# A change to a kernel

A Trainium2 kernel in raw Bass. Each change is traced through the code before it is run; then its result is given, and at the end why.

## The inputs

From the reference program:

~~~python
D_MODEL = 2048
BATCH = 1
SEQ = 256
DEPTH = 1
CHUNK = 64
Q_BLOCK = 128
D_PLE = 256
EPS = 1e-6
POOL_WIDTH = D_MODEL // 2
POOL_WINDOWS = (2, 4, 8, 16)
POOL_GROUPS = len(POOL_WINDOWS)
POOL_GROUP_WIDTH = POOL_WIDTH // POOL_GROUPS
V_HEAD = 128
MLA_HEADS = (D_MODEL // 2) // V_HEAD
MLA_WIDTH = MLA_HEADS * V_HEAD
QK_NOPE = 128
QK_ROPE = 64
QK_HEAD = QK_NOPE + QK_ROPE
Q_LORA = 512
KV_LORA = 512
ROPE_THETA = 10000.0
MIX_WIDTH = POOL_WIDTH + MLA_WIDTH
IN_COLS = POOL_WIDTH + Q_LORA + KV_LORA + QK_ROPE
PEER_HEADS = 8
PEER_NKEYS = 128
PEER_EXPERTS = PEER_NKEYS * PEER_NKEYS
PEER_DKEY = 256
PEER_HALF = PEER_DKEY // 2
PEER_TOPK = 16
PEER_TOK_BLOCK = 128
N_ATT_HEADS = 8
HEAD_DIM = 128
ATT_WIDTH = N_ATT_HEADS * HEAD_DIM
MOBA_BLOCK = 256
MOBA_TOPK = 3
Q_CHUNK = 128
N_SGU_GROUPS = 8
SGU_GROUP_DIM = 128
SGU_WIDTH = N_SGU_GROUPS * SGU_GROUP_DIM
SGU_CHUNK = 128
IN_WIDTH = 4 * ATT_WIDTH + 3 * SGU_WIDTH + 2 * D_MODEL
NEG_INF = -1e30
def setup_inputs(seed=0):
    out = dict(first_inputs(seed))
    for name, value in second_inputs(seed + 1).items():
        if name != "x":
            out[name + "_2"] = value
    return out
def setup_inputs(seed=0):
    import zlib
    import numpy as np
    out = dict(_drawn_inputs(seed))
    spreads = {}
    factors = {'mix_norm_gain': 3.028,
     'q_lat_gain': 8.0,
     'kv_lat_gain': 6.671,
     'q_norm_gain': 8.0,
     'k_norm_gain': 7.377,
     'ple_norm_gain': 193.078,
     'norm_g_2': 8.0,
     'q_norm_g_2': 34.932,
     'k_norm_g_2': 90.876,
     'sgu_norm_g_2': 24.292,
     'b_spatial_2': 9.861,
     'ffn_norm_gain': 4.114}
    for name, (base, spread) in spreads.items():
        noise = np.random.default_rng([zlib.crc32(name.encode()), seed]).standard_normal(out[name].shape)
        drawn = base * np.exp(spread * noise) if base else spread * noise
        out[name] = __import__('jax').numpy.asarray(drawn.astype(out[name].dtype))
    for name, factor in factors.items():
        out[name] = (out[name] * factor).astype(out[name].dtype)
    return out
~~~

## The kernel

This version passes the check below. Parts that the changes do not touch are left out, as marked.

~~~python
from contextlib import ExitStack
import numpy as np
import concourse.bass as bass
from concourse import mybir
F32, F32R = mybir.dt.float32, mybir.dt.float32r
I32, U32 = mybir.dt.int32, mybir.dt.uint32
ALU, ACT = mybir.AluOpType, mybir.ActivationFunctionType
AX = mybir.AxisListType.X
S = 256
NT = 2
D = 2048
DK = 16
EPS = 1e-6
POOL_W, POOL_WINDOWS = 1024, (2, 4, 8, 16)
NH, QN, QR, LORA = 8, 128, 64, 512
# ... lines 16 to 19 left out
CW = 2048
NC = 512
RAW = 4
# ... lines 23 to 38 stand in the diff
KEYS = 41
C_IN, C_ROPE, C_POOL, C_UQ, C_UKV, C_OUT, C_KEYS, C_PQ, C_PROJ, C_GATE, C_IN2, C_MERGE, C_OUT2, CHUNKS = (
# ... lines 41 to 46 stand in the diff
               ("b_spatial", 8), ("q_nope", 1), ("k_nope", 1)):
# ... lines 48 to 57 left out
SIGNALS = (
    "hi_done", "lo_done", "used", "evac0", "evac1", "consts",
    "turned", "turned_hi", "turned_lo", "squared", "mean_ok", "root_ok", "rstd_ok", "angle_ok", "sin_ok",
    "lat_T", "lat_hi", "lat_lo", "lat_sq", "lat_mean", "lat_root",
    "pool_mm", "pool_hi", "pool_lo", "ypool_mm", "ypool_hi", "ypool_lo",
# ... lines 63 to 69 stand in the diff
    "pv2_mm", "pv2_out", "att_T", "att_hi", "att_lo", "ws_ok",
    "gelu_ok", "sgu_sq", "sgu_ok", "silu_b", "sgu_mm", "sgu_out", "sgu_gated", "sgu_T", "sgu_hi", "sgu_lo",
    "merged_ok", "v_step",
    "load_x", "load_cols", "load_rows", "load_pos", "load_pool_op", "load_p", "load_ffn", "load_ws", "load_out",
)
def build(nc, x, cols, rows, positions, ffn_gain, pool_op, p_t, w_spatial_t, weights, expert_u, expert_v, out):
    with ExitStack() as ctx:
        def sb(name, shape, dt=F32):
            return ctx.enter_context(nc.sbuf_tensor(name, shape, dt))
        def placed():
            return -(-nc.sbuf_base // 32) * 32
        def over(name, base, at, shape, dt=F32R):
            return nc.alloc_sbuf_tensor_at(name, [128] + shape, dt, offset=base + 4 * at)
# ... lines 83 to 89 stand in the diff
        xT_at = placed()
        xT = sb("xT", [128, 2, DK * S], F32R)
        h = sb("h", [128, NT, D])
        W_at = placed()
        W = sb("W", [128, 20736])
        colv = sb("colv", [128, N_COLS])
        rowv = sb("rowv", [128, N_ROWS])
        ident = sb("ident", [128, 128])
# ... lines 98 to 101 left out
        st = sb("st", [128, 96])
        idx = sb("idx", [128, NT, 128], I32)
        gate = sb("gate", [128, NT, 128])
        act = sb("act", [128, NT, 128])
        ps = ctx.enter_context(nc.psum_tensor("ps", [128, 8, 512], F32))
        def w(at, *shape):
            n = int(np.prod(shape))
            v = W[:, at:at + n]
            if len(shape) == 2:
                v = v.rearrange("p (a b) -> p a b", a=shape[0])
            elif len(shape) == 3:
                v = v.rearrange("p (a b c) -> p a b c", a=shape[0], b=shape[1])
            return v
        def row(name, n):
            return rowv[:, ROWS[name]:ROWS[name] + n]
        def heads(ap, n):
            return ap.rearrange("p (h d) -> p h d", h=n)
        def per_head(ap, n, d):
            return ap.unsqueeze(2).broadcast_to([128, n, d])
        def per_dim(ap, n, d):
            return ap.unsqueeze(1).broadcast_to([128, n, d])
        def two(ap, g):
            return ap[:, 2 * g:2 * g + 2, :].rearrange("p k s -> p (k s)")
# ... lines 125 to 137 left out
        KH, KL = over("KH", W_at, 16384, [CW]), over("KL", W_at, 18432, [CW])
        xn = w(0, NT, D)
# ... lines 140 to 155 stand in the diff
        wsT = W[:, 18432:18432 + AW]
        q2T, k2T = W[:, 14336:16384], W[:, 16384:18432]
# ... lines 158 to 165 left out
        def split_into(c):
            return (KH[:, :], KL[:, :]) if c == C_KEYS else (whi[:, c % SPL, :], wlo[:, c % SPL, :])
        def banks_of(b):
            return 2 * (b % 2)
        def evac_of(b):
            return sem[f"evac{b % 2}"], b // 2 + 1
        class Topk:
            def __init__(self, nh, at):
# ... lines 174 to 185 left out
                self.part_f = [piece(16) for _ in range(2)]
                self.e_f = [piece(16) for _ in range(2)]
                self.best_u, self.top_u = best_u.bitcast(U32), top_u.bitcast(U32)
# ... lines 189 to 201 stand in the diff
            g.affine_select(out=ident[:, :], in_=tmp[:, 0:128], compare_op=ALU.is_equal, fill=0.0, base=0,
# ... lines 203 to 207 left out
                            pattern=[[-1, 128]], channel_multiplier=1).then_inc(sem["consts"], 1)
# ... lines 209 to 238 stand in the diff
        def tensor_program(pe):
            def matmul3(o, a, b, start, stop):
# ... lines 241 to 247 stand in the diff
                pe.wait_ge(sem["lo_done"], c + 1)
                hi, lo = whi[:, c % SPL, :], wlo[:, c % SPL, :]
                nk = 4 if cols_n == NC else DK
                for k in range(nk):
                    for t in range(NT):
# ... lines 253 to 259 stand in the diff
                for qn in range(n_q):
                    block_step(b, c + qn, qn, n_q, **kw)
            def turn(bank, src, g, signal):
                for k in range(2):
                    for t in range(NT):
                        m = pe.transpose(ps[:, bank, (2 * k + t) * 128:(2 * k + t + 1) * 128], src(t, 2 * g + k), ident[:, :])
                m.then_inc(signal, 1)
            def h_of(t, k):
                return h[:, t, k * 128:(k + 1) * 128]
            def entry(e, part, src=h_of):
                for g in (2 * part, 2 * part + 1):
                    if g >= 4:
                        pe.wait_ge(sem["turned_lo"], 8 * e + g - 3)
                    turn(4 + g % 4, src, g, sem["turned"])
# ... lines 274 to 292 left out
            pe.wait_ge(sem["squared"], 2)
# ... lines 294 to 308 left out
            pe.wait_ge(sem["lo_done"], C_POOL + 1)
# ... lines 310 to 321 left out
            pe.transpose(ps[:, 4, 0:128], ident[:, :], ident[:, :]).then_inc(sem["used"], 1)
# ... lines 323 to 383 left out
            for n in range(4):
                block_step(B_OUT + n, C_OUT + 8 + 2 * n, 0, 2, q0=8)
                if n:
                    pe.wait_ge(evac_of(B_OUT + n - 1)[0], evac_of(B_OUT + n - 1)[1])
                    entry(E_FFN, n - 1)
                block_step(B_OUT + n, C_OUT + 9 + 2 * n, 1, 2, q0=8)
            pe.wait_ge(sem["lo_done"], C_KEYS + 1)
            pe.wait_ge(sem["turned_lo"], 8 * E_FFN + 5)
            pe.transpose(ps[:, 4, 0:128], ident[:, :], ident[:, :]).then_inc(sem["used"], 1)
            def query_step(i):
                if i == 0:
                    entry_ready(E_FFN, 0)
                if i < 3:
# ... lines 397 to 435 stand in the diff
                    b = B_PROJ + 2 * c + n
                    pe.wait_ge(evac_of(b - 2)[0], evac_of(b - 2)[1])
                    for t in range(NT):
                        for k in range(2):
                            cs = slice((n * 2 + k) * NC, (n * 2 + k + 1) * NC)
# ... lines 441 to 462 stand in the diff
            entry(E_PLE, 1)
            for n in range(4):
                for qn in range(4):
# ... lines 466 to 470 left out
                    if n == 3 and qn in (1, 2, 3):
                        if qn == 1:
                            pe.wait_ge(sem["squared"], 6)
# ... lines 474 to 597 left out
        def scalar_program(a):
# ... lines 599 to 608 stand in the diff
                    bank = ps[:, 4 + g % 4, :]
                    a.wait_ge(sem["turned"], 8 * e + g + 1)
                    if GAINS[e] is None:
                        a.activation(two(xh, g), bank, ACT.Copy).then_inc(sem["turned_hi"], 1)
# ... lines 613 to 617 left out
            def square_rows(e, t):
                if t == 0:
                    a.wait_ge(sem["turned_lo"], 8 * e + 8)
                if t:
                    a.wait_ge(sem["squared"], 2 * e + 1)
                a.activation(junk, h[:, t, :], ACT.Square, accum_out=st[:, RSTD + t:RSTD + t + 1]).then_inc(sem["squared"], 1)
# ... lines 624 to 649 left out
            a.wait_ge(sem["used"], C_ROPE + 1)
# ... lines 651 to 701 left out
            a.wait_ge(sem["used"], C_OUT)
            for (dst, g, gain), n in zip(puts, (2, 4, 6, 8, 10, 12)):
                a.wait_ge(sem["head_T"], n)
                s = 1.0 if gain is None else colv[:, gain:gain + 1]
                a.activation(dst[:, g * 512:(g + 1) * 512], ps[:, 4 + g % 4, :], ACT.Copy, scale=s).then_inc(sem["head_put_a"], 1)
# ... lines 707 to 715 left out
            for k in range(0, NH, 2):
                a.wait_ge(sem["prob_T"], k + 1)
                a.activation(pT[:, k, :], ps[:, 4 + k % 4, 0:384], ACT.Copy).then_inc(sem["prob_put_a"], 1)
            a.wait_ge(sem["used"], C_UKV + 4)
            for g in range(NH // 2):
                a.wait_ge(sem["pv_mm"], g + 1)
                a.activation(two(xh[:, 8:16, :], g), ps[:, 6 + g % 2, :], ACT.Copy).then_inc(sem["pv_hi"], 1)
            for n in range(4):
                split(34 + 2 * n)
                if n:
# ... lines 726 to 732 stand in the diff
                if i == 1:
                    entry(E_FFN, 3, C_KEYS + 1)
                    square_rows(E_FFN, 0)
                if i == 2:
                    square_rows(E_FFN, 1)
# ... lines 738 to 812 stand in the diff
                a.wait_ge(sem["used"], last + 1)
# ... lines 814 to 817 left out
                m.then_inc(evac_of(b)[0], 1)
# ... lines 819 to 923 left out
            for n in range(4):
# ... lines 925 to 930 left out
                a.wait_ge(*evac_of(B_OUT2 + n))
                for t in range(NT):
                    a.dma_start(out[t * 128:(t + 1) * 128, n * NC:(n + 1) * NC], h[:, t, n * NC:(n + 1) * NC]).then_inc(sem["load_out"], 16)
            a.wait_ge(sem["load_out"], 16 * 4 * NT)
        def vector_program(v):
            steps = [0]
            def own(ins):
                ins.then_inc(sem["v_step"], 1)
                steps[0] += 1
                return steps[0]
            def settled(n=None):
                v.wait_ge(sem["v_step"], n or steps[0])
# ... lines 943 to 949 stand in the diff
                    v.wait_ge(sem["turned_hi"], 8 * e + g + 1)
                    if GAINS[e] is None:
                        v.tensor_tensor(two(xl, g), bank, two(xh, g).bitcast(F32), ALU.subtract).then_inc(sem["turned_lo"], 1)
# ... lines 953 to 958 left out
            def row_rstd(e):
                ss = st[:, RSTD:RSTD + NT]
                v.wait_ge(sem["squared"], 2 * e + 2)
                v.tensor_scalar(ss, ss, 1.0 / D, EPS, ALU.mult, ALU.add).then_inc(sem["mean_ok"], 1)
                v.wait_ge(sem["root_ok"], e + 1)
                v.reciprocal(ss, ss).then_inc(sem["rstd_ok"], 1)
                v.wait_ge(sem["rstd_ok"], e + 1)
            def scaled_out(b, c, dst, scale, cols_n=NC):
                v.wait_ge(sem["used"], c + 1)
                for t in range(NT):
                    m = v.tensor_scalar(dst(t), ps[:, banks_of(b) + t, 0:cols_n], st[:, scale + t:scale + t + 1], None, ALU.mult)
                m.then_inc(evac_of(b)[0], 1)
            def residual_in(b, c, at):
                v.wait_ge(sem["used"], c + 1)
# ... lines 973 to 975 left out
            def angles():
# ... lines 977 to 980 left out
                ang, turns = tmp[:, 256:320].rearrange("p (t f) -> p t f", t=NT), tmp[:, 320:384].rearrange("p (t f) -> p t f", t=NT)
# ... lines 982 to 1135 left out
            for t in range(NT):
# ... lines 1137 to 1140 left out
                v.tensor_tensor(prob[t], prob[t], per_head(sums, NH, (t + 1) * 128), ALU.mult).then_inc(sem["prob_ok"], 1)
# ... lines 1142 to 1144 left out
            for g in range(NH // 2):
                v.wait_ge(sem["pv_hi"], g + 1)
                v.tensor_tensor(two(xl[:, 8:16, :], g), ps[:, 6 + g % 2, :], two(xh[:, 8:16, :], g).bitcast(F32),
                                ALU.subtract).then_inc(sem["pv_lo"], 1)
# ... lines 1149 to 1155 left out
            def query_step(i):
                split(43 + i)
                if i == 1:
                    entry(E_FFN, 3)
                if i == 3:
                    row_rstd(E_FFN)
# ... lines 1162 to 1168 stand in the diff
            v.wait_ge(sem["load_ffn"], 16)
# ... lines 1170 to 1177 stand in the diff
                        lambda s_, o, i: v.max_index(i[:, 0:8], o[:, 0:8], s_),
# ... lines 1179 to 1190 left out
            def best_experts(tk, best, best_f, idx_out, gate_out, between, signal):
# ... lines 1192 to 1205 left out
                for j in range(2):
# ... lines 1207 to 1214 left out
                    own(v.tensor_reduce(tk.e_f[j].rearrange("p h a -> p (h a)"), cand.rearrange("p h a b -> p (h a) b"), AX, ALU.add))
                settled()
                own(v.scalar_tensor_tensor(tk.e_f[0], tk.e_f[0], float(NKEYS), tk.e_f[1], ALU.mult, ALU.add))
# ... lines 1218 to 1254 stand in the diff
            best1_fv = best1_f.rearrange("p (n a b) -> p n a b", n=NH, a=2)
            def keys_later(n):
                best_keys(one_head, s1[:, n * 256:(n + 1) * 256].rearrange("p (h a b) -> p h a b", h=1, a=2),
                          best1v[:, n:n + 1], best1_fv[:, n:n + 1], nothing)
# ... lines 1259 to 1331 stand in the diff
                peer_in(1, 0, b)
            entry(E_PLE, 0)
            entry(E_PLE, 1)
            for n in range(4):
# ... lines 1336 to 1344 left out
                cs = slice(n * NC, (n + 1) * NC)
                v.wait_ge(*evac_of(B_GATE + n))
# ... lines 1347 to 1417 left out
            def merge_step(n, i):
                c, b = C_MERGE + 12 * n + i, B_MERGE + 4 * n
                cs = slice(n * NC, (n + 1) * NC)
                split(c + 1)
                if i == 5:
                    v.wait_ge(sem["used"], c + 1)
# ... lines 1424 to 1428 left out
                    v.wait_ge(sem["used"], c + 1)
# ... lines 1430 to 1486 left out
def kernel(**inputs):
# ... lines 1488 to 1502 left out
    weights = np.concatenate([blocks_of(w_in[:, :D]), rope[None], pool, blocks_of(a["w_uq"]), blocks_of(a["w_ukv"]),
# ... lines 1504 to 1514 left out
    for g, win in enumerate(POOL_WINDOWS):
        for t in range(S):
            lo = max(0, t - win + 1)
            pool_op[lo:t + 1, g, t] = f32(1) / f32(t + 1 - lo)
            pool_op[t, g, t] -= f32(1)
    arrays = dict(
        x=a["x"][0], cols=cols, rows=rows, positions=a["positions"].reshape(NT, 128).T, ffn_gain=a["ffn_norm_gain"][None],
        pool_op=pool_op.reshape(NT, 128, 4 * S).transpose(1, 0, 2).reshape(128, NT * 4 * S),
        p_t=a["p"][0, 0].T.reshape(2, 128, S).transpose(1, 0, 2).reshape(128, 2 * S),
        w_spatial_t=a["w_spatial_2"].transpose(2, 0, 1).reshape(128, 8 * 128),
        weights=weights, expert_u=a["expert_u"], expert_v=a["expert_v"])
# ... lines 1526 to 1532 left out
~~~

## The check

Each version is built for the chip and then run in the instruction-level simulator with its race detector on. The run must end, and the outputs must be finite and agree with the reference within bounds. A version can fail by a data race, a semaphore race, a deadlock, NaN or inf, wrong values, a read of memory that it has not written, or a refusal by the build. The simulator fills memory that was never written with NaN and refuses most reads of bytes that still belong to an earlier tile.

## Change 1, to the kernel above

~~~diff
--- before.py
+++ after.py
@@ -23,16 +23,27 @@
 SPL = 2
 GR = 8
 UNITS = 16
-LAG = 2
+LAG = 1
 DIAGS = 8
 TAIL = UNITS - LAG
-ROW_ORDER = [(kind, unit, j) for p in range(UNITS) for j in range(16) for kind, unit in (("u", p + LAG), ("v", p)) if unit < UNITS]
+ROW_ORDER = ([("u", unit, j) for unit in range(LAG) for j in range(16)]
+             + [(kind, unit, j) for p in range(UNITS) for j in range(16) for kind, unit in (("u", p + LAG), ("v", p)) if unit < UNITS])
 ROW_AT = {what: n for n, what in enumerate(ROW_ORDER)}
-EARLY = 2
-SCHEDULE = (["d", "", "", "d", "", "", "", "d", "", "d", "", "s", "s"],
-            ["dr", "r", "dr", "r", "r", "dr", "r", "dr", "r", "r", "sr", "r", "s"],
-            ["dr", "r", "dr", "r", "r", "dr", "r", "dr", "r", "r", "sr", "r", "s"],
-            ["p"] + ["r"] * 12)
+FEW_ROWS = 48
+LAST_ROWS = 16
+SCHEDULE = (["d", "", "", "d", "", "", "", "d", "", "d", "", "", ""],
+            ["rw", "r", "rd", "r", "rd", "r", "rd", "rr", "rd", "rr", "r", "rr", "r"],
+            ["rw", "r", "r", "ro", "r", "rs", "r", "rr", "r", "rr", "r", "rr", "r"],
+            ["rw", "r", "r", "ro", "r", "r", "r", "rr", "r", "rr", "r", "rr", "r"])
+def slot_of_row(n):
+    if n < FEW_ROWS:
+        return n % 4
+    if n >= len(ROW_ORDER) - LAST_ROWS:
+        return (0, 1, 4, 5, 6, 7)[n % 6]
+    return n % GR
+SLOT_OF = [slot_of_row(n) for n in range(len(ROW_ORDER))]
+ROW_ROUND = [SLOT_OF[:n + 1].count(SLOT_OF[n]) for n in range(len(ROW_ORDER))]
+ROW_BEFORE = [max((m for m in range(n) if SLOT_OF[m] == SLOT_OF[n]), default=None) for n in range(len(ROW_ORDER))]
 NEG = -1e30
 Z_W = D + QR
 RSTD = 0
@@ -41,6 +52,10 @@
     0, 16, 17, 18, 21, 25, 41, 42, 58, 60, 76, 132, 180, 196)
 B_IN, B_ROPE, B_UQ, B_UKV, B_POOL, B_OUT, B_PQ, B_PROJ, B_GATE, B_IN2, B_MERGE, B_OUT2 = (
     0, 4, 5, 8, 12, 16, 20, 24, 28, 32, 46, 62)
+TWO_RAW = range(C_PQ + 6, C_GATE + 2)
+RAW_OF = [c % 2 if c in TWO_RAW else c % RAW for c in range(CHUNKS)]
+RAW_ROUND = [RAW_OF[:c + 1].count(RAW_OF[c]) for c in range(CHUNKS)]
+RAW_BEFORE = [max((b for b in range(c) if RAW_OF[b] == RAW_OF[c]), default=None) for c in range(CHUNKS)]
 E_MIX, E_FFN, E_PLE, E_NORM2, E_MERGED = range(5)
 COLS, _at = {}, 0
 for _n, _w in (("mix", 16), ("ffn", 16), ("ple", 16), ("norm2", 16), ("pool_scale", 8), ("q_lat", 4), ("kv_lat", 4),
@@ -63,7 +78,7 @@
     "head_sq", "head_mean", "head_root", "heads_ok", "head_T", "head_put_v", "head_put_a",
     "score_mm", "score_masked", "score_max", "score_exp", "prob_ok", "prob_T", "prob_put_v", "prob_put_a",
     "pv_mm", "pv_hi", "pv_lo",
-    "proj_mm", "query_T", "query_hi", "query_lo", "query_mm", "query_out", "pT_hi", "pT_lo", "chosen", "early_used",
+    "proj_mm", "query_T", "query_hi", "query_lo", "query_mm", "query_out", "pT_hi", "pT_lo", "chosen",
     "idx1_ok", "u_used", "v_used", "tail_used", "gate_in", "gate_exp", "act_ok", "w_ok", "diag_ok", "peer_in", "emb_ok",
     "grp_sq", "grp_mean", "grp_root", "grp_ok", "silu_a", "head2_T", "head2_put_v", "head2_put_a",
     "score2_mm", "score2_masked", "score2_max", "score2_exp", "prob2_ok", "prob2_T", "prob2_put_v", "prob2_put_a",
@@ -83,7 +98,6 @@
         sem = {n: ctx.enter_context(nc.semaphore(n)) for n in SIGNALS}
         landed = [ctx.enter_context(nc.semaphore(f"landed{r}")) for r in range(RAW)]
         row_in = [ctx.enter_context(nc.semaphore(f"row_in{r}")) for r in range(GR)]
-        early_in = [ctx.enter_context(nc.semaphore(f"early_in{r}")) for r in range(2)]
         raw = sb("raw", [128, RAW, CW])
         whi = sb("whi", [128, SPL, CW], F32R)
         wlo = sb("wlo", [128, SPL, CW], F32R)
@@ -140,16 +154,15 @@
         ffn_row = W[:, 14336:14336 + D]
         qb = w(4096, NT, NC)
         qh, ql = over("qh", W_at, 6144, [4, S]), over("ql", W_at, 7168, [4, S])
-        s0 = [W[:, 5120:5120 + NC], W[:, 8192:8192 + NC]]
+        s0 = [W[:, 5120:5120 + NC], W[:, 5632:5632 + NC]]
         s1 = W[:, 12288:12288 + D]
-        pTs = w(10752, 2, S)
-        pTh, pTl = over("pTh", W_at, 11264, [2, S]), over("pTl", W_at, 11776, [2, S])
+        pTs = w(6144, 2, S)
+        pTh, pTl = over("pTh", W_at, 6656, [2, S]), over("pTl", W_at, 7168, [2, S])
         proj = w(16384, NT, D)
-        early = [W[:, 8704:8704 + D], ffn_row]
         xT_rows = over("xT_rows", xT_at, 0, [4, D], F32)
-        slots = [xT_rows[:, r, :] for r in range(4)] + [W[:, 4096 + r * D:4096 + (r + 1) * D] for r in range(4)]
-        diag = w(14848, DIAGS, 128)
-        best1, best1_f = W[:, 14336:14592], W[:, 14592:14848]
+        slots = [W[:, 8192:8192 + D], W[:, 10240:10240 + D], raw[:, 2, :], raw[:, 3, :]] + [xT_rows[:, r, :] for r in range(4)]
+        diag = w(14336, DIAGS, 128)
+        best1, best1_f = W[:, 15360:15616], W[:, 15616:15872]
         junk = ps[:, 4:8, :].rearrange("p a b -> p (a b)")
         sg = tmp[:, :].rearrange("p (t n) -> p t n", t=NT)
         B = w(0, NT, 7 * AW)
@@ -189,13 +202,26 @@
         two_heads = Topk(2, 0)
         one_head = Topk(1, 256)
         s_now = tmp[:, 0:256]
+        def rows_used(eng, n):
+            kind, unit, j = ROW_ORDER[n]
+            if kind == "u":
+                eng.wait_ge(sem["u_used"], 16 * unit + j + 1)
+            else:
+                eng.wait_ge(sem["v_used"], 16 * unit + j + 1)
+                if unit >= TAIL:
+                    eng.wait_ge(sem["tail_used"], 16 * (unit - TAIL) + j + 1)
+        def row_landed(eng, n):
+            eng.wait_ge(row_in[SLOT_OF[n]], 16 * ROW_ROUND[n])
         def sync_program(sp):
             for t in range(NT):
                 sp.dma_start(h[:, t, :], x[t * 128:(t + 1) * 128, :]).then_inc(sem["load_x"], 16)
             for c in range(CHUNKS):
-                if c >= RAW:
-                    sp.wait_ge(sem["used"], c - RAW + 1)
-                sp.dma_start(raw[:, c % RAW, :], weights[c]).then_inc(landed[c % RAW], 16)
+                if RAW_BEFORE[c] is not None:
+                    sp.wait_ge(sem["lo_done"], RAW_BEFORE[c] + 1)
+                if c == TWO_RAW.stop:
+                    for slot in (2, 3):
+                        rows_used(sp, max(n for n in range(len(ROW_ORDER)) if SLOT_OF[n] == slot))
+                sp.dma_start(raw[:, RAW_OF[c], :], weights[c]).then_inc(landed[RAW_OF[c]], 16)
         def gpsimd_program(g):
             g.memset(tmp[:, 0:128], 1.0).then_inc(sem["consts"], 1)
             g.wait_ge(sem["consts"], 1)
@@ -209,30 +235,19 @@
             def gather(dst, table, t, c, signal):
                 g.indirect_dma_start(dst, None, table[:, :],
                                      bass.IndirectOffsetOnAxis(idx[:, t, c:c + 1], 0)).then_inc(signal, 16)
-            for r in range(EARLY * 16):
-                g.wait_ge(sem["chosen"], 1)
-                if r >= 2:
-                    g.wait_ge(sem["early_used"], r - 1)
-                gather(early[r % 2], expert_u, 0, r, early_in[r % 2])
-            g.wait_ge(sem["early_used"], EARLY * 16)
-            g.wait_ge(sem["pT_lo"], 1)
-            g.wait_ge(sem["query_out"], 8)
-            g.wait_ge(evac_of(B_PROJ + 3)[0], evac_of(B_PROJ + 3)[1])
-            g.wait_ge(evac_of(B_PROJ + 2)[0], evac_of(B_PROJ + 2)[1])
-            g.wait_ge(sem["chosen"], 4)
+            g.wait_ge(sem["lo_done"], TWO_RAW.start)
             for n, (kind, unit, j) in enumerate(ROW_ORDER):
-                if n >= GR:
-                    kind0, unit0, j0 = ROW_ORDER[n - GR]
-                    if kind0 == "u":
-                        g.wait_ge(sem["u_used"], 16 * (unit0 - LAG) + j0 + 1)
-                    else:
-                        g.wait_ge(sem["v_used"], 16 * unit0 + j0 + 1)
-                        if unit0 >= TAIL:
-                            g.wait_ge(sem["tail_used"], 16 * (unit0 - TAIL) + j0 + 1)
-                if kind == "u" and unit >= NH and j == 0:
-                    g.wait_ge(sem["idx1_ok"], unit - NH + 1)
+                if ROW_BEFORE[n] is not None:
+                    rows_used(g, ROW_BEFORE[n])
+                if n == FEW_ROWS:
+                    g.wait_ge(sem["used"], C_PROJ)
+                if kind == "u" and j == 0:
+                    if unit >= NH:
+                        g.wait_ge(sem["idx1_ok"], unit - NH + 1)
+                    elif unit % 2 == 0:
+                        g.wait_ge(sem["chosen"], unit // 2 + 1)
                 t, c = unit // NH, 16 * (unit % NH) + j
-                gather(slots[n % GR], expert_u if kind == "u" else expert_v, t, c, row_in[n % GR])
+                gather(slots[SLOT_OF[n]], expert_u if kind == "u" else expert_v, t, c, row_in[SLOT_OF[n]])
             g.wait_ge(sem["load_ws"], 16)
             g.affine_select(out=heads(wsT, 8), in_=heads(wsT, 8), compare_op=ALU.is_ge, fill=0.0, base=0,
                             pattern=[[0, 8], [1, 128]], channel_multiplier=-1).then_inc(sem["ws_ok"], 1)
@@ -241,7 +256,7 @@
                 pe.matmul(o, a[0], b[0], start=start, stop=False)
                 pe.matmul(o, a[0], b[1], start=False, stop=False)
                 return pe.matmul(o, a[1], b[0], start=False, stop=stop)
-            def block_step(b, c, qn, n_q, q0=0, cols_n=NC, lhs=None):
+            def block_step(b, c, qn, n_q, q0=0, cols_n=NC, lhs=None, bank=None):
                 lh, ll = lhs or (xh, xl)
                 if qn == 0 and b >= 2:
                     pe.wait_ge(evac_of(b - 2)[0], evac_of(b - 2)[1])
@@ -253,7 +268,7 @@
                         s = slice(t * 128, (t + 1) * 128)
                         cs = slice(k * cols_n, (k + 1) * cols_n)
                         ks = q0 + qn * 4 + k
-                        m = matmul3(ps[:, banks_of(b) + t, 0:cols_n], (lh[:, ks, s], ll[:, ks, s]), (hi[:, cs], lo[:, cs]),
+                        m = matmul3(ps[:, (banks_of(b) if bank is None else bank) + t, 0:cols_n], (lh[:, ks, s], ll[:, ks, s]), (hi[:, cs], lo[:, cs]),
                                     start=(qn == 0 and k == 0), stop=(qn == n_q - 1 and k == nk - 1))
                 m.then_inc(sem["used"], 1)
             def block(b, c, n_q, **kw):
@@ -397,39 +412,35 @@
                     entry_ready(E_FFN, i)
                 if i == 3:
                     entry_ready(E_FFN, 3)
-                block_step(B_PQ + i // 4, C_PQ + i, i % 4, 4)
+                block_step(B_PQ + i // 4, C_PQ + i, i % 4, 4, bank=0)
                 if i == 1:
                     pe.wait_ge(evac_of(B_OUT + 3)[0], evac_of(B_OUT + 3)[1])
                     entry(E_FFN, 3)
             def query_turn(n):
                 pe.wait_ge(evac_of(B_PQ + n)[0], evac_of(B_PQ + n)[1])
                 if n == 0:
-                    pe.wait_ge(sem["squared"], 4)
+                    pe.wait_ge(evac_of(B_OUT + 3)[0], evac_of(B_OUT + 3)[1])
                 else:
-                    pe.wait_ge(sem["query_lo"], 2 * n)
+                    pe.wait_ge(sem["query_out"], 2 * n)
                 for g in range(2):
-                    turn(4 + g, lambda t, k: qb[:, t, k * 128:(k + 1) * 128], g, sem["query_T"])
+                    for k in range(2):
+                        for t in range(NT):
+                            m = pe.transpose(ps[:, 2 + g, (2 * k + t) * 128:(2 * k + t + 1) * 128],
+                                             qb[:, t, (2 * g + k) * 128:(2 * g + k + 1) * 128], ident[:, :])
+                    m.then_inc(sem["query_T"], 1)
             def query_scores(n):
                 pe.wait_ge(sem["query_lo"], 2 * n + 2)
                 for t in range(NT):
-                    if n:
-                        pe.wait_ge(sem["query_out"], 2 * n - 1 + t)
                     for k in range(4):
                         s = slice(t * 128, (t + 1) * 128)
                         c = slice((4 * n + k) * 128, (4 * n + k + 1) * 128)
-                        m = matmul3(ps[:, 6 + t, k * 128:(k + 1) * 128], (qh[:, k, s], ql[:, k, s]), (KH[:, c], KL[:, c]), start=True, stop=True)
+                        m = matmul3(ps[:, 2 + t, k * 128:(k + 1) * 128], (qh[:, k, s], ql[:, k, s]), (KH[:, c], KL[:, c]), start=True, stop=True)
                     m.then_inc(sem["query_mm"], 1)
-            for i in range(4):
-                query_step(i)
-            query_turn(0)
-            query_scores(0)
-            for n in range(1, 4):
-                for i in range(4 * n, 4 * n + 4):
-                    query_step(i)
-                query_turn(n)
-                query_scores(n)
-            pe.wait_ge(sem["pT_lo"], 1)
-            for c in range(2):
+            def proj_step(c):
+                if c == 0:
+                    pe.wait_ge(sem["pT_lo"], 1)
+                    pe.wait_ge(sem["query_out"], 8)
+                    pe.wait_ge(evac_of(B_PQ + 3)[0], evac_of(B_PQ + 3)[1])
                 pe.wait_ge(sem["lo_done"], C_PROJ + c + 1)
                 hi, lo = whi[:, (C_PROJ + c) % SPL, :], wlo[:, (C_PROJ + c) % SPL, :]
                 for n in range(2):
@@ -441,22 +452,35 @@
                             m = matmul3(ps[:, banks_of(b) + t, :], (pTh[:, k, t * 128:(t + 1) * 128], pTl[:, k, t * 128:(t + 1) * 128]),
                                         (hi[:, cs], lo[:, cs]), start=(k == 0), stop=(k == 1))
                     m.then_inc(sem["proj_mm"] if n == 0 else sem["used"], 1)
-            pe.wait_ge(sem["query_out"], 8)
-            pe.wait_ge(sem["query_lo"], 8)
-            pe.wait_ge(evac_of(B_PROJ + 2)[0], evac_of(B_PROJ + 2)[1])
-            pe.wait_ge(evac_of(B_PROJ + 3)[0], evac_of(B_PROJ + 3)[1])
+            for n in range(3):
+                for i in range(4 * n, 4 * n + 4):
+                    query_step(i)
+                query_turn(n)
+                query_scores(n)
+            pe.wait_ge(sem["squared"], 4)
             for unit in range(UNITS):
                 t = unit // NH
                 banks = range(4) if unit < TAIL else range(2)
+                if unit == NH:
+                    pe.wait_ge(evac_of(B_PROJ + 2)[0], evac_of(B_PROJ + 2)[1])
+                    pe.wait_ge(evac_of(B_PROJ + 3)[0], evac_of(B_PROJ + 3)[1])
                 for j in range(16):
                     n, i = ROW_AT["v", unit, j], 16 * unit + j
                     pe.wait_ge(sem["diag_ok"], i + 1)
-                    pe.wait_ge(row_in[n % GR], 16 * (n // GR + 1))
+                    row_landed(pe, n)
                     for b in banks:
                         last = UNITS - 1 if b < 2 else TAIL - 1
-                        m = pe.matmul(ps[:, (4 if t == 0 else 0) + b, :], diag[:, i % DIAGS, :], slots[n % GR][:, b * NC:(b + 1) * NC],
+                        m = pe.matmul(ps[:, (4 if t == 0 else 0) + b, :], diag[:, i % DIAGS, :], slots[SLOT_OF[n]][:, b * NC:(b + 1) * NC],
                                       start=(unit % NH == 0 and j == 0), stop=(unit == (last if t else NH - 1) and j == 15))
                     m.then_inc(sem["v_used"], 1)
+                    if unit == 0 and j in (1, 4, 7, 10):
+                        query_step(12 + j // 3)
+                    if unit == 1 and j == 1:
+                        query_turn(3)
+                    if unit == 1 and j == 4:
+                        query_scores(3)
+                    if unit == 4 and j in (3, 9):
+                        proj_step(j // 9)
             pe.wait_ge(sem["peer_in"], 7)
             entry(E_PLE, 0)
             pe.wait_ge(sem["peer_in"], 8)
@@ -599,10 +623,10 @@
             def load(name, dst, src):
                 a.dma_start(dst, src).then_inc(sem["load_" + name], 16)
             def split(c):
-                a.wait_ge(landed[c % RAW], 16 * (c // RAW + 1))
+                a.wait_ge(landed[RAW_OF[c]], 16 * RAW_ROUND[c])
                 if c >= SPL and c != C_KEYS:
                     a.wait_ge(sem["used"], c - SPL + 1)
-                a.activation(split_into(c)[0], raw[:, c % RAW, :], ACT.Copy).then_inc(sem["hi_done"], 1)
+                a.activation(split_into(c)[0], raw[:, RAW_OF[c], :], ACT.Copy).then_inc(sem["hi_done"], 1)
             def entry(e, part, used):
                 a.wait_ge(sem["used"], used)
                 for g in (2 * part, 2 * part + 1):
@@ -726,7 +750,6 @@
                     entry(E_FFN, n - 1, C_OUT + 9 + 2 * n)
                 split(35 + 2 * n)
             load("ffn", ffn_row, ffn_gain.broadcast_to([128, D]))
-            load("p", w(10752, 2, S), p_t.rearrange("p (k s) -> p k s", k=2))
             split(42)
             def query_step(i):
                 split(43 + i)
@@ -738,75 +761,82 @@
                 if i == 3:
                     root(2, st[:, RSTD:RSTD + NT], "mean_ok", "root_ok")
                     a.wait_ge(sem["rstd_ok"], 2)
-                if i % 4 == 3:
-                    b = B_PQ + i // 4
-                    a.wait_ge(sem["used"], C_PQ + i + 1)
-                    if i > 3:
-                        a.wait_ge(sem["query_T"], 2 * (i // 4))
-                    for t in range(NT):
-                        m = a.activation(qb[:, t, :], ps[:, banks_of(b) + t, :], ACT.Copy, scale=st[:, RSTD + t:RSTD + t + 1])
-                    m.then_inc(evac_of(b)[0], 1)
+            def query_block_out(n):
+                a.wait_ge(sem["used"], C_PQ + 4 * n + 4)
+                if n:
+                    a.wait_ge(sem["query_T"], 2 * n)
+                for t in range(NT):
+                    m = a.activation(qb[:, t, :], ps[:, t, :], ACT.Copy, scale=st[:, RSTD + t:RSTD + t + 1])
+                m.then_inc(evac_of(B_PQ + n)[0], 1)
             def query_turn(n):
                 for g in range(2):
                     a.wait_ge(sem["query_T"], 2 * n + g + 1)
                     if n:
                         a.wait_ge(sem["query_mm"], 2 * n)
-                    a.activation(two(qh, g), ps[:, 4 + g, :], ACT.Copy).then_inc(sem["query_hi"], 1)
+                    a.activation(two(qh, g), ps[:, 2 + g, :], ACT.Copy).then_inc(sem["query_hi"], 1)
             def query_scores(n):
                 for t in range(NT):
                     a.wait_ge(sem["query_mm"], 2 * n + t + 1)
                     if t == 0 and n >= 2:
                         a.wait_ge(sem["chosen"], n - 1)
                     dst = s1[:, n * NC:(n + 1) * NC] if t else s0[n % 2]
-                    a.activation(dst, ps[:, 6 + t, :], ACT.Copy).then_inc(sem["query_out"], 1)
-            for i in range(4):
-                query_step(i)
-            query_turn(0)
-            query_scores(0)
-            a.wait_ge(sem["load_p"], 16)
-            a.activation(pTh[:, :, :], pTs, ACT.Copy).then_inc(sem["pT_hi"], 1)
-            for n in range(1, 4):
-                for i in range(4 * n, 4 * n + 4):
-                    query_step(i)
-                query_turn(n)
-                query_scores(n)
-            split(59)
-            for c in range(2):
+                    a.activation(dst, ps[:, 2 + t, :], ACT.Copy).then_inc(sem["query_out"], 1)
+            def gate_exps(k):
+                ap = gate[:, 0, 32 * k:32 * k + 32] if k < 4 else gate[:, 1, :]
+                a.wait_ge(sem["gate_in"], k + 1)
+                a.activation(ap, ap, ACT.Exp).then_inc(sem["gate_exp"], 1)
+            def gelu_unit(unit):
+                t, c = unit // NH, 16 * (unit % NH)
+                a.wait_ge(sem["u_used"], 16 * (unit + 1))
+                a.activation(act[:, t, c:c + 16], act[:, t, c:c + 16], ACT.Gelu_apprx_tanh).then_inc(sem["act_ok"], 1)
+            def proj_out(c):
                 for n in range(2):
                     b = B_PROJ + 2 * c + n
                     a.wait_ge(*((sem["proj_mm"], c + 1) if n == 0 else (sem["used"], C_PROJ + c + 1)))
-                    if b == B_PROJ:
-                        a.wait_ge(sem["query_mm"], 8)
                     for t in range(NT):
                         m = a.activation(proj[:, t, (2 * c + n) * NC:(2 * c + n + 1) * NC], ps[:, banks_of(b) + t, :], ACT.Copy)
                     m.then_inc(evac_of(b)[0], 1)
-            def gate_exps(t):
-                a.wait_ge(sem["gate_in"], t + 1)
-                a.activation(gate[:, t, :], gate[:, t, :], ACT.Exp).then_inc(sem["gate_exp"], 1)
-            def gelu_unit(unit):
-                t, c = unit // NH, 16 * (unit % NH)
-                if unit < LAG:
-                    a.wait_ge(sem["early_used"], 16 * (unit + 1))
-                else:
-                    a.wait_ge(sem["u_used"], 16 * (unit - LAG + 1))
-                a.activation(act[:, t, c:c + 16], act[:, t, c:c + 16], ACT.Gelu_apprx_tanh).then_inc(sem["act_ok"], 1)
-            split(60)
-            split(61)
-            gate_exps(0)
-            for unit in range(LAG):
-                gelu_unit(unit)
+            for n in range(3):
+                for i in range(4 * n, 4 * n + 4):
+                    query_step(i)
+                query_block_out(n)
+                query_turn(n)
+                query_scores(n)
+                if n == 1:
+                    gate_exps(0)
             for unit in range(UNITS):
                 t = unit // NH
+                gelu_unit(unit)
                 a.wait_ge(sem["w_ok"], unit + 1)
                 for j in range(16):
                     i, c = 16 * unit + j, 16 * (unit % NH) + j
                     if i >= DIAGS:
                         a.wait_ge(sem["v_used"], i - DIAGS + 1)
                     a.activation(diag[:, i % DIAGS, :], ident[:, :], ACT.Copy, scale=act[:, t, c:c + 1]).then_inc(sem["diag_ok"], 1)
-                    if j == 3 and LAG <= unit + 1 < UNITS:
-                        gelu_unit(unit + 1)
-                    if j == 3 and unit == 5:
-                        gate_exps(1)
+                    if unit == 0 and j in (1, 4, 7, 10):
+                        query_step(12 + j // 3)
+                    if unit == 1 and j == 3:
+                        query_turn(3)
+                    if unit == 1 and j == 6:
+                        query_scores(3)
+                    if unit in (1, 2, 3) and j == 1:
+                        gate_exps(unit)
+                    if unit == 3 and j == 0:
+                        a.wait_ge(sem["query_mm"], 8)
+                        a.wait_ge(sem["query_lo"], 8)
+                        load("p", pTs, p_t.rearrange("p (k s) -> p k s", k=2))
+                    if unit == 3 and j == 8:
+                        a.wait_ge(sem["load_p"], 16)
+                        a.activation(pTh[:, :, :], pTs, ACT.Copy).then_inc(sem["pT_hi"], 1)
+                        split(59)
+                    if unit == 4 and j in (8, 14):
+                        proj_out(j // 14)
+                    if unit == 5 and j in (2, 8):
+                        split(60 + j // 8)
+                    if unit == 7 and j == 4:
+                        gate_exps(4)
+                if unit == 0:
+                    query_block_out(3)
             entry(E_PLE, 0, C_GATE)
             entry(E_PLE, 1, C_GATE)
             def sigmoids(b, last, sg_free, n):
@@ -943,7 +973,7 @@
             def split(c):
                 hi, lo = split_into(c)
                 v.wait_ge(sem["hi_done"], c + 1)
-                v.tensor_tensor(lo, raw[:, c % RAW, :], hi.bitcast(F32), ALU.subtract).then_inc(sem["lo_done"], 1)
+                v.tensor_tensor(lo, raw[:, RAW_OF[c], :], hi.bitcast(F32), ALU.subtract).then_inc(sem["lo_done"], 1)
             def entry(e, part):
                 for g in (2 * part, 2 * part + 1):
                     bank = ps[:, 4 + g % 4, :]
@@ -1162,7 +1192,7 @@
             def query_turn(n):
                 for g in range(2):
                     v.wait_ge(sem["query_hi"], 2 * n + g + 1)
-                    v.tensor_tensor(two(ql, g), ps[:, 4 + g, :], two(qh, g).bitcast(F32), ALU.subtract).then_inc(sem["query_lo"], 1)
+                    v.tensor_tensor(two(ql, g), ps[:, 2 + g, :], two(qh, g).bitcast(F32), ALU.subtract).then_inc(sem["query_lo"], 1)
             for i in range(4):
                 query_step(i)
             query_turn(0)
@@ -1170,8 +1200,6 @@
             v.wait_ge(*evac_of(B_OUT + 3))
             for t in range(NT):
                 own(v.scalar_tensor_tensor(xn[:, t, :], h[:, t, :], st[:, RSTD + t:RSTD + t + 1], ffn_row, ALU.mult, ALU.mult))
-            v.wait_ge(sem["pT_hi"], 1)
-            v.tensor_tensor(pTl[:, :, :], pTs, pTh[:, :, :].bitcast(F32), ALU.subtract).then_inc(sem["pT_lo"], 1)
             def top16(sets, between):
                 last = [steps[0]] * len(sets)
                 todo = [lambda s_, o, i: v.max(o[:, 0:8], s_),
@@ -1218,37 +1246,71 @@
                 settled()
                 v.tensor_copy(idx_out, tk.e_f[0]).then_inc(signal, 1)
                 own(v.tensor_copy(gate_out, tk.top.rearrange("p h a -> p (h a)")))
-            def early_dots():
-                for r in range(EARLY * 16):
-                    slot = early[r % 2]
-                    v.wait_ge(early_in[r % 2], 16 * (r // 2 + 1))
-                    v.tensor_tensor_reduce(slot, slot, xn[:, 0, :], 1.0, 0.0, ALU.mult, ALU.add, act[:, 0, r:r + 1]).then_inc(sem["early_used"], 1)
-                    yield
+            def gates_in(t, cs):
+                n = (cs.stop - cs.start) // 16
+                g3 = heads(gate[:, t, cs], n)
+                settled()
+                own(v.tensor_copy(st[:, 72:72 + n].unsqueeze(2), g3[:, :, 0:1]))
+                settled()
+                v.tensor_tensor(g3, g3, per_head(st[:, 72:72 + n], n, 16), ALU.subtract).then_inc(sem["gate_in"], 1)
+            def gates_out(t, cs, k):
+                n = (cs.stop - cs.start) // 16
+                g3 = heads(gate[:, t, cs], n)
+                v.wait_ge(sem["gate_exp"], k + 1)
+                own(v.tensor_reduce(st[:, 56:56 + n], g3, AX, ALU.add))
+                settled()
+                own(v.reciprocal(st[:, 56:56 + n], st[:, 56:56 + n]))
+                settled()
+                own(v.tensor_tensor(g3, g3, per_head(st[:, 56:56 + n], n, 16), ALU.mult))
+                settled()
+            def unit_weights(unit):
+                t, cs = unit // NH, slice(16 * (unit % NH), 16 * (unit % NH) + 16)
+                v.wait_ge(sem["act_ok"], unit + 1)
+                v.tensor_tensor(act[:, t, cs], act[:, t, cs], gate[:, t, cs], ALU.mult).then_inc(sem["w_ok"], 1)
+            def dot(unit, j):
+                t, n, c = unit // NH, ROW_AT["u", unit, j], 16 * (unit % NH) + j
+                row_landed(v, n)
+                slot = slots[SLOT_OF[n]]
+                v.tensor_tensor_reduce(slot, slot, xn[:, t, :], 1.0, 0.0, ALU.mult, ALU.add, act[:, t, c:c + 1]).then_inc(sem["u_used"], 1)
+            def peer_in(t, bank, b):
+                cs = slice(b * NC, (b + 1) * NC)
+                v.tensor_tensor(h[:, t, cs], ps[:, bank + b, :], h[:, t, cs], ALU.add).then_inc(sem["peer_in"], 1)
+            def pair_cols(n):
+                return slice(32 * n, 32 * n + 32)
             def at_step(n):
                 todo = iter(SCHEDULE[n])
-                query = iter(range(4 * n + 4, 4 * n + 8))
-                turns = [n + 1]
+                chunks = iter(range(4, 8) if n == 0 else range(12, 16))
+                rows_ = iter(range(16))
                 def go():
                     for what in next(todo):
                         if what == "d":
-                            query_step(next(query))
+                            query_step(next(chunks))
                         elif what == "s":
-                            if turns:
-                                query_turn(turns.pop())
-                        elif what == "p":
-                            split(C_PROJ + 1)
+                            query_turn(n + 1)
+                        elif what == "w":
+                            unit_weights(n - 1)
+                        elif what == "o":
+                            gates_out(0, pair_cols(n - 1), n - 1)
                         else:
-                            next(early_row, None)
+                            dot(n, next(rows_))
                 return go
-            early_row = early_dots()
             for n in range(4):
                 hd, go = 2 * n, at_step(n)
                 v.wait_ge(sem["query_out"], 2 * n + 1)
                 best_keys(two_heads, s0[n % 2].rearrange("p (h a b) -> p h a b", h=2, a=2), two_heads.best, two_heads.best_f, go)
                 best_experts(two_heads, two_heads.best, two_heads.best_f, idx[:, 0, hd * 16:(hd + 2) * 16].rearrange("p (h a) -> p h a", h=2),
                              gate[:, 0, hd * 16:(hd + 2) * 16], go, sem["chosen"])
-            for _ in early_row:
-                pass
+                gates_in(0, pair_cols(n))
+                if n == 0:
+                    query_turn(1)
+                    for j in range(16):
+                        dot(0, j)
+                        if j == 1:
+                            gates_out(0, pair_cols(0), 0)
+                        if j in (2, 5, 8, 11):
+                            query_step(8 + j // 3)
+                        if j == 14:
+                            query_turn(2)
             def nothing():
                 pass
             best1v = best1.rearrange("p (n a b) -> p n a b", n=NH, a=2)
@@ -1259,73 +1321,48 @@
             def experts_later(n):
                 best_experts(one_head, best1v[:, n:n + 1], best1_fv[:, n:n + 1], idx[:, 1, n * 16:(n + 1) * 16].unsqueeze(1),
                              gate[:, 1, n * 16:(n + 1) * 16], nothing, sem["idx1_ok"])
-            def gates_in(t):
-                g3 = heads(gate[:, t, :], NH)
-                settled()
-                own(v.tensor_copy(st[:, 72:80].unsqueeze(2), g3[:, :, 0:1]))
-                settled()
-                v.tensor_tensor(g3, g3, per_head(st[:, 72:80], NH, 16), ALU.subtract).then_inc(sem["gate_in"], 1)
-            def gates_out(t):
-                g3 = heads(gate[:, t, :], NH)
-                v.wait_ge(sem["gate_exp"], t + 1)
-                own(v.tensor_reduce(st[:, 56:64], g3, AX, ALU.add))
-                settled()
-                own(v.reciprocal(st[:, 56:64], st[:, 56:64]))
-                settled()
-                own(v.tensor_tensor(g3, g3, per_head(st[:, 56:64], NH, 16), ALU.mult))
-                settled()
-            def unit_weights(unit):
-                t, cs = unit // NH, slice(16 * (unit % NH), 16 * (unit % NH) + 16)
-                v.wait_ge(sem["act_ok"], unit + 1)
-                v.tensor_tensor(act[:, t, cs], act[:, t, cs], gate[:, t, cs], ALU.mult).then_inc(sem["w_ok"], 1)
-            def peer_in(t, bank, b):
-                cs = slice(b * NC, (b + 1) * NC)
-                v.tensor_tensor(h[:, t, cs], ps[:, bank + b, :], h[:, t, cs], ALU.add).then_inc(sem["peer_in"], 1)
-            split(60)
-            split(61)
-            gates_in(0)
-            gates_out(0)
-            for unit in range(LAG):
-                unit_weights(unit)
             v.wait_ge(sem["query_out"], 8)
-            for p in range(TAIL):
-                unit = p + LAG
-                t = unit // NH
+            for p in range(3, TAIL):
                 for j in range(16):
-                    n, c = ROW_AT["u", unit, j], 16 * (unit % NH) + j
-                    v.wait_ge(row_in[n % GR], 16 * (n // GR + 1))
-                    v.tensor_tensor_reduce(slots[n % GR], slots[n % GR], xn[:, t, :], 1.0, 0.0, ALU.mult, ALU.add, act[:, t, c:c + 1]).then_inc(sem["u_used"], 1)
-                    if p < 4:
+                    dot(p + LAG, j)
+                    if j == 0:
+                        unit_weights(p)
+                    if p == 3 and j == 4:
+                        gates_out(0, pair_cols(3), 3)
+                    if 3 <= p < 7:
                         if j in (2, 8):
-                            keys_later(2 * p + j // 8)
+                            keys_later(2 * (p - 3) + j // 8)
                         if j in (5, 11):
-                            experts_later(2 * p + j // 11)
-                    if p == 5 and j == 0:
-                        gates_in(1)
-                    if p == 5 and j == 5:
-                        gates_out(1)
+                            experts_later(2 * (p - 3) + j // 11)
+                    if p == 3 and j == 13:
+                        v.wait_ge(sem["pT_hi"], 1)
+                        v.tensor_tensor(pTl[:, :, :], pTs, pTh[:, :, :].bitcast(F32), ALU.subtract).then_inc(sem["pT_lo"], 1)
+                        split(59)
+                    if p == 5 and j in (4, 10):
+                        split(60 + j // 10)
+                    if p == 7 and j == 1:
+                        gates_in(1, slice(0, 128))
+                    if p == 7 and j == 6:
+                        gates_out(1, slice(0, 128), 4)
                     if p == 8 and j == 4:
                         v.wait_ge(sem["v_used"], 128)
                         for b in range(4):
                             peer_in(0, 4, b)
-                    if j == 8 and p + 1 >= LAG:
-                        unit_weights(p + 1)
             v.wait_ge(sem["v_used"], 16 * TAIL)
             for b in (2, 3):
                 peer_in(1, 0, b)
             for i in range(16 * LAG):
                 unit, j = TAIL + i // 16, i % 16
                 n, c = ROW_AT["v", unit, j], 16 * (unit % NH) + j
-                if i == 8:
-                    unit_weights(UNITS - 1)
                 if j == 0:
+                    unit_weights(unit)
                     v.wait_ge(sem["w_ok"], unit + 1)
-                v.wait_ge(row_in[n % GR], 16 * (n // GR + 1))
+                row_landed(v, n)
                 if i:
                     v.wait_ge(sem["tail_used"], i)
                 else:
                     v.wait_ge(sem["peer_in"], 6)
-                v.scalar_tensor_tensor(h[:, 1, D // 2:], slots[n % GR][:, D // 2:], act[:, 1, c:c + 1], h[:, 1, D // 2:],
+                v.scalar_tensor_tensor(h[:, 1, D // 2:], slots[SLOT_OF[n]][:, D // 2:], act[:, 1, c:c + 1], h[:, 1, D // 2:],
                                        ALU.mult, ALU.add).then_inc(sem["tail_used"], 1)
             v.wait_ge(sem["v_used"], 16 * UNITS)
             for b in (0, 1):
~~~

### Trace

1. Hunks in order.
 - LAG 2→1, `ROW_ORDER` with a `u` prefix, `SCHEDULE`, and `SLOT_OF`, `ROW_ROUND`, `ROW_BEFORE`.
 - `TWO_RAW`, `RAW_OF`, `RAW_ROUND`, `RAW_BEFORE` for the `raw` slots.
 - `early_used` and `early_in` removed.
 - W offsets: `s0[1]`, `pTs/pTh/pTl`, `slots`, `diag`, `best1`.
 - `rows_used`, `row_landed`; sync waits on `lo_done`; the gather loop.
 - PE: query blocks in banks 0,1, turns and scores in banks 2,3, chunks 54..59 inside the expert loop.
 - Scalar and Vector: the same interleaving; t=0 gates handled per pair of heads.

2. Row tables. The order holds 16 + 15·32 + 16 = 512 rows. n=0..15 is u0; n=16+32p+2j is u(p+1,j), and the next n is v(p,j); n=496..511 is v15. Slots: n<48 uses 0..3, 48..495 uses n%8, and the last 16 use (0,1,4,5,6,7)[n%6]. `ROW_ROUND` counts uses of the same slot, so `row_in[slot]` thresholds match. Each gather waits for the previous user of its slot, so one `row_in` never has two DMAs in flight. The Trainium skill warns against exactly that sharing; `rows_used(g, ROW_BEFORE[n])` closes it.

3. Raw slots. `TWO_RAW` = range(48, 62). Chunks 46, 47 are the last in slots 2, 3; 48..61 alternate 0, 1. Do gathers into `raw[:, 2, :]` overtake a reader? `g.wait_ge(sem["lo_done"], 48)` follows Vector's read of chunk 47, itself after `hi_done`. On return, c=62 waits for rows 490 (u15,13) and 491 (v14,13), the last in slots 2 and 3. Neither unit needs chunk 62. Chunk 64 waits for 60 and 65 for 61. Replacing `used` by `lo_done` is sound, since the low split is the last printed read of raw. Closed.

4. W layout: xn 0..4096, qb 4096..5120, s0 5120..6144, qh 6144..7168, ql 7168..8192, slots 0 and 1 8192..12288, s1 12288..14336, diag 14336..15360, best1 pair 15360..15872, proj and KH/KL from 16384. diag and best1 lie on `ffn_row`; xn is its printed reader, its operations are `own`, and settled waits occur before `unit_weights(0)` and hence before any diag. pTs/pTh lie on qh and pTl on ql: `load("p")` waits for `query_mm` 8 and `query_lo` 8, so both are dead. Closed.

5. xT slots 4..7. The first such gather is n=52. At n=48 the queue waits `used` ≥ 58, after chunk 57's matmuls, the last of the query blocks reading xh/xl. At the end, tail row i=15 waits `tail_used` 15, and its own slot is 511%6=1, slot 1 in W. So `peer_in` 7, which admits `entry(E_PLE, 0)`, follows every xT row read. Closed.

6. PSUM. Query block n always sits in banks 0,1. Block b=21 waits only for evac of 19 in `block_step`, but `query_turn(0)` has already waited for evac of 20; likewise turns 1 and 2 cover b=22 and b=23. Turn n enters banks 2,3 after `query_out` 2n, or after evac of B_OUT+3 for n=0. Scores follow `query_lo` 2n+2. Projections b=24..27 use banks 0,2,0,2 after evac of 23 and `query_out` 8. Expert sums use 4..7 for t=0, after `squared` 4 frees junk; unit 8 enters 0..3 after evac of 26 and 27. No two engines meet in a bank.

7. Deadlock, opening. Each `SCHEDULE` list has 13 entries as before, and lists 1..3 hold 16 `r`. n=0 splits 47..50, so `lo_done` 48 is reached before any dot. `gates_in` precedes `query_turn(1)`; Scalar's `query_scores(1)` needs that turn, then `gate_exps(0)` finds `gate_in` 1. Vector's `gates_out` at j=1 needs that Exp only. Splits 51..54 at j=2,5,8,11 need chunks 49..52 used, which PE reaches after `query_scores(1)`. `query_turn(2)` at j=14 completes Scalar's third block before `gelu_unit(0)`. No cycle.

8. Unit 0 with four slots. `dot(1,0)` is n=16, slot 0, after row 12. Then `unit_weights(0)` releases diag. `dot(1,3)` is n=22 and needs gather 21, v(0,2), which needs v(0,0) used. PE's chunk 54 after j=1 needs `lo_done` 55, already reached. Split 56 at Scalar j=4 needs chunk 54; split 57 at j=7 needs chunk 55, taken by PE after j=4; split 58 at j=10 needs chunk 56, after j=7. Vector's matching `d` entries follow dots 2, 4, 6 and 9, whose gathers 19, 23, 27, 33 need at most v(0,6) used. `dot(1,15)`, n=46, needs v(0,12); PE's chunk 57 after j=10 needs `lo_done` 58. Row 48 then waits `chosen` 2, issued after the last `go`. Every wait points backward.

9. Units 1..4. `query_turn(3)`: PE after v(1,1), Scalar at j=3, Vector after `dot(2,5)`, n=58, whose gather 57 needs v(1,0). PE scores after v(1,4), diag for it comes after Scalar's turn, and Scalar reads scores at j=6. `gates_out` 1, 2, 3 follow `gate_exps` at j=1 of units 1, 2, 3, with `gate_in` already there. `dot(4,13)` needs v(3,8) used, whose diag precedes the `pT_hi` and split 59 at unit 3, j=8. PE's proj c=1 follows v(4,9); Scalar's first output at j=8 supplies evac of 24 earlier. Closed.

10. Later trips. Splits 60, 61 at unit 5 need `used` 59 and 60, given by the projections. Units 0..7 use gate pairs whose `gates_out` precedes their weights; t=1 gates finish at p=7, before `unit_weights(8)`. u8 waits `idx1_ok` 1, produced at p=3. `dot` runs through unit 15 at p=14; v15 weights come in the tail, with `gelu_unit(15)` waiting `u_used` 256.

11. Semaphores and data. `s0[n%2]` is rewritten after `chosen` n−1, qb after `query_T` 2n, qh after `query_mm` 2n; ql follows `query_hi`. `evac` increments of the two parities stay ordered by PE waits. Gate columns: `gates_in` settles first, and Exp and weights are joined by semaphores. `gates_out` now runs inside a top-k pass on st[56:58]; whether the left-out Topk scratch uses those columns is not printed, and no printed line shows a clash.

12. Weighing. No suspicion reaches a failure. The riskiest new access is the gather into raw slots 2, 3; it is closed by `lo_done` 48 on entry and `rows_used` at chunk 62 on return. The interleaving of three engines in unit 0 was the likeliest deadlock, and its waits are acyclic. The forecast is a pass, with some doubt left for the unprinted lines.

Verdict before the run: it passes the check (chance of passing: 80 in 100).

### Result

The version passed the check. It also gave the right result on a Trainium2 chip.

## Why change 1 passed

A near version deadlocked:

~~~text
DeadlockException: Deadlock detected!
simulate(): machine quiescent with 52 timeline(s) still parked — deadlock:
  core 0 I-10250: parked on SemWait { wait: SyncWait { sync_type: semaphore, id: 149, ant_name: Some("query_mm"), wait_mode: sem_ge_imm, wait_value: Some(5), wait_reg: None }, receive_overhead_ns: 4 }
  core 0 I-12112: parked on SemWait { wait: SyncWait { sync_type: semaphore, id: 160, ant_name: Some("act_ok"), wait_mode: sem_ge_imm, wait_value: Some(1), wait_reg: None }, receive_overhead_ns: 7 }
[cut]
~~~

From that version to this one:

~~~diff
--- before.py
+++ after.py
@@ -33,6 +33,6 @@
 LAST_ROWS = 16
 SCHEDULE = (["d", "", "", "d", "", "", "", "d", "", "d", "", "", ""],
-            ["rw", "rs", "rd", "r", "rd", "r", "rd", "rr", "rd", "rr", "r", "rr", "r"],
-            ["rw", "rs", "r", "ro", "r", "r", "r", "rr", "r", "rr", "r", "rr", "r"],
+            ["rw", "r", "rd", "r", "rd", "r", "rd", "rr", "rd", "rr", "r", "rr", "r"],
+            ["rw", "r", "r", "ro", "r", "rs", "r", "rr", "r", "rr", "r", "rr", "r"],
             ["rw", "r", "r", "ro", "r", "r", "r", "rr", "r", "rr", "r", "rr", "r"])
 def slot_of_row(n):
@@ -820,5 +820,5 @@
                     if unit == 1 and j == 6:
                         query_scores(3)
-                    if unit in (1, 2, 3) and j == 10:
+                    if unit in (1, 2, 3) and j == 1:
                         gate_exps(unit)
                     if unit == 3 and j == 0:
@@ -1310,4 +1310,6 @@
                         if j in (2, 5, 8, 11):
                             query_step(8 + j // 3)
+                        if j == 14:
+                            query_turn(2)
             def nothing():
                 pass
~~~

The easiest place to break is the order of Vector's `query_turn(2)` and `unit_weights(0)`. Scalar runs three query blocks, ending in `query_scores(2)`, before `gelu_unit(0)`, the source of `act_ok` 1. That block waits `query_mm` 2·2+0+1 = 5; PE's scores wait `query_lo` 2·2+2 = 6, which only Vector's `query_turn(2)` completes.

Here `if j == 14:` / `query_turn(2)` runs in the n = 0 dot loop, before step 1 opens with `"rw"`, whose `w` waits `act_ok` 1. The ring never closes.

The near version lacked that line and had `"rs"` as the second entry of list 1. So Vector met `w` first and parked on `act_ok` 1; its turn stood behind that wait; PE's scores lacked `query_lo` 6; Scalar parked on `query_mm` 5, ahead of the gelu. The message prints both waits with these values. The rule comes from the code: each engine's program meets its waits in order, so a wait cannot precede the instruction that its producer needs.

The other edits, `gate_exps` from j 10 to 1 and the `s` of list 2 moved to its sixth entry, were not run separately; traced by hand, neither is needed to explain the printed waits.

The trace in hindsight. The forecast was right. Step 7 decided it: "`query_turn(2)` at j=14 completes Scalar's third block before `gelu_unit(0)`", with step 8 placing `unit_weights(0)` later.

Step 7 is false in one detail: "chunks 49..52 used, which PE reaches after `query_scores(1)`". Chunk 49 is `C_PQ` + 7, in block n = 1, so PE uses it before `query_turn(1)`; only 50..52 come after. This is harmless, as that order is earlier.

Steps 3, 8 and 11 lean partly on left-out lines: other reads of `raw`, where `chosen` falls among the `go` calls, and the Topk scratch against `st[:, 56:58]`. The passing run shows no failure from these. Step 12 named the gather into `raw` as the riskiest access and the interleaving in unit 0 as the likeliest deadlock; the near version did deadlock, at the entry to unit 0, in the ordering that step 7 had checked for this version.

To carry over. When work is interleaved across in-order engine programs, check each turn one engine owes another against every wait, such as `act_ok` 1, that its own program meets before issuing that turn.
